# A change to a kernel

A Trainium2 kernel in raw Bass. Each change is traced through the code before it is run; then its result is given, and at the end why.

## The inputs

From the reference program:

~~~python
D_MODEL = 2048
BATCH = 1
SEQ = 256
DEPTH = 1
Q_BLOCK = 128
ROPE_THETA = 10000.0
NORM_EPS = 1e-6
MLA_HEADS = 8
MLA_NOPE_DIM = 128
MLA_ROPE_DIM = 64
MLA_V_DIM = 128
MLA_Q_LORA = 512
MLA_KV_LORA = 256
MLA_OUT = MLA_HEADS * MLA_V_DIM
DIFF_HEADS = 4
DIFF_HEAD_DIM = 128
DIFF_V_DIM = 2 * DIFF_HEAD_DIM
DIFF_W = DIFF_HEADS * 2 * DIFF_HEAD_DIM
DIFF_OUT = DIFF_HEADS * DIFF_V_DIM
MIX_WIDTH = MLA_OUT + DIFF_OUT
IN_SPLITS = (MLA_Q_LORA, MLA_KV_LORA, MLA_ROPE_DIM, DIFF_W, DIFF_W, DIFF_W)
IN_WIDTH = sum(IN_SPLITS)
MEM_TOKENS = 256
X_HEADS = 4
X_HEAD_DIM = 128
X_WIDTH = X_HEADS * X_HEAD_DIM
FFN_HIDDEN = int(math.ceil(8 * D_MODEL / 3 / 256) * 256)
PLE_DIM = 256
HEAD_DIM = 128
ATTN_HEADS = 8
RET_HEADS = 8
ATTN_WIDTH = ATTN_HEADS * HEAD_DIM
RET_WIDTH = RET_HEADS * HEAD_DIM
MIX_WIDTH_2 = ATTN_WIDTH + RET_WIDTH
IN_COLS = 3 * ATTN_WIDTH + 4 * RET_WIDTH
D_FF = -(-(8 * D_MODEL) // (3 * 256)) * 256
MOBA_BLOCK = 256
MOBA_TOPK = 3
MOBA_Q_CHUNK = 32
def setup_inputs(seed=0):
    out = dict(first_inputs(seed))
    for name, value in second_inputs(seed + 1).items():
        if name != "x":
            out[name + "_2"] = value
    return out
def setup_inputs(seed=0):
    import zlib
    import numpy as np
    out = dict(_drawn_inputs(seed))
    spreads = {}
    factors = {'g_q_lat': 8.0,
     'g_kv_lat': 8.0,
     'g_diff_sub': 3.783,
     'g_xattn': 8.0,
     'g_mem': 8.0,
     'g_ffn': 3.384,
     'q_norm_2': 8.0,
     'k_norm_2': 8.0,
     'g_ret_2': 2.997,
     'g_ple_2': 22.25,
     'b_ple_gate_2': 200.0}
    for name, (base, spread) in spreads.items():
        noise = np.random.default_rng([zlib.crc32(name.encode()), seed]).standard_normal(out[name].shape)
        drawn = base * np.exp(spread * noise) if base else spread * noise
        out[name] = __import__('jax').numpy.asarray(drawn.astype(out[name].dtype))
    for name, factor in factors.items():
        out[name] = (out[name] * factor).astype(out[name].dtype)
    return out
~~~

## The kernel

This version passes the check below. Parts that the changes do not touch are left out, as marked.

~~~python
from contextlib import ExitStack, contextmanager
import numpy as np
import concourse.bass as bass
from concourse import mybir
F32 = mybir.dt.float32
F32R = mybir.dt.float32r
I32 = mybir.dt.int32
ALU = mybir.AluOpType
ACT = mybir.ActivationFunctionType
AX = mybir.AxisListType
P = 128
T = 256
TT = T // P
# ... lines 14 to 17 left out
UK = 2
UE = UK * NB
RING = 4
MLA_H, NOPE, ROPE, Q_LAT, KV_LAT = 8, 128, 64, 512, 256
# ... lines 22 to 32 left out
BCOLS = CB * T
VECTORS = (("g_mix", KC), ("g_q_lat", Q_LAT // P), ("g_kv_lat", KV_LAT // P), ("g_xattn", KC), ("g_mem", KC),
# ... lines 35 to 40 left out
VN = sum(n for _, n in VECTORS)
# ... lines 42 to 49 left out
U_IN = (Q_LAT + 512 + 3 * 1024) // NB * (KC // UK)
U_UQ = 3 * (Q_LAT // P // UK)
U_UKV = 4 * (KV_LAT // P // UK)
U_X = KC // UK
U_RES = D // NB * (KC // UK)
U_XO = D // NB * (CB // UK)
U_MLP = 2 * sum(GROUPS) * (KC // UK) + sum(D // NB * g * CB // UK for g in GROUPS)
U_IN2 = 14 * (KC // UK)
U_PLE = D // NB * (PLE // P // UK)
# ... lines 59 to 67 left out
    def add(self, n=1):
        self.fixed += n
        return self.value()
# ... lines 71 to 92 left out
def nth(n, kinds):
    return sum(kind in kinds for kind, _ in JOBS[:n + 1])
# ... lines 95 to 99 left out
def two_blocks(nc: bass.Bass, stream, x_in, vectors, consts, tables, positions, out):
    with ExitStack() as ctx:
# ... lines 102 to 113 left out
        heads = sb("heads", [P, 14 * BCOLS])
        tmp_a = sb("tmp_a", [P, BCOLS])
# ... lines 116 to 123 left out
        r_aux = heads[:, 54 * T:55 * T + TT]
# ... lines 125 to 141 left out
        block_taken = sem("block_taken")
        rows_ready = sem("rows_ready")
        squares_ready = sem("squares_ready")
# ... lines 145 to 170 left out
        def chunks(t, first, n=CB):
            return t[:, first * T:(first + n) * T]
# ... lines 173 to 183 left out
        cos_n, sin_n = tab[:, 2 * T:3 * T], tab[:, 3 * T:4 * T]
        probs = (tmp_a, tmp_b, tmp_d)
        both_pt = pt[:, :, :].rearrange("p a b -> p (a b)")
        DQ, DK, DV, QN, QR, KN, MV, KR = 0, 8, 16, 24, 32, 36, 44, 52
# ... lines 188 to 190 left out
        NU = KC // UK
# ... lines 192 to 195 left out
        def _(sp):
# ... lines 197 to 219 left out
        def _(pool):
# ... lines 221 to 226 left out
        def _(pe):
            units, blocks, operands, seen, tiles, means, rotated, spreads = (Tally() for _ in range(8))
            job = [0]
            norm, mix = (norm_hi, norm_lo), (mix_hi, mix_lo)
# ... lines 231 to 234 left out
            def one_block(n_units, act, k0=0, token_major=False, need=None, mid=None, mid_at=5):
                mids = mid if isinstance(mid, dict) else {mid_at: mid} if mid else {}
                act_hi, act_lo = act
                blocks.add()
                slot = (blocks.fixed - 1) % 2
                if blocks.fixed > 2:
                    pe.wait_ge(block_taken, blocks.value(2))
                for ki in range(n_units):
                    units.add()
                    s = (units.fixed - 1) % RING
                    pe.wait_ge(raw_read, unit_split())
                    if need:
                        pe.wait_ge(*need(ki))
                    for c in range(TT if token_major else CB):
                        for kk in range(UK):
                            k = k0 + ki * UK + kk
                            clear = ki == 0 and kk == 0 and (token_major or c % 2 == 0)
                            if token_major:
                                order = ((w_hi, act_hi), (w_lo, act_hi), (w_hi, act_lo))
                            else:
                                order = ((w_hi, act_hi), (w_hi, act_lo), (w_lo, act_hi))
                            for i, (w, a) in enumerate(order):
                                if token_major:
                                    last = pe.matmul(acc[:, slot, c * NB:(c + 1) * NB],
                                                     a[:, k * T + c * P:k * T + (c + 1) * P],
                                                     w[:, s, kk * NB:(kk + 1) * NB], start=clear and i == 0,
                                                     stop=ki == n_units - 1, skip_group_check=True)
                                else:
                                    last = pe.matmul(acc[:, slot, c * T:(c + 1) * T],
                                                     w[:, s, kk * NB + c * P:kk * NB + (c + 1) * P],
                                                     a[:, k * T:(k + 1) * T], start=clear and i == 0,
                                                     stop=ki == n_units - 1, skip_group_check=True)
                    last.then_inc(w_used, 1)
                    if ki in mids:
                        mids[ki]()
# ... lines 270 to 327 left out
            def operand_need(base):
                return lambda ki: (operand_ready, base + ki * UK // CB + 1)
            def residual(n_units, act, need=None, mid=None, peel=False):
                if mid or peel:
                    one_block(n_units, act, need=need, mid=mid)
                    one_block(n_units, act)
                with turns(pe, NBD // 2 - bool(mid or peel), {units: 2 * n_units, blocks: 2}):
                    for _ in range(2):
                        one_block(n_units, act, need=None if mid or peel else need)
            def mlp(need):
                for g, n in enumerate(GROUPS):
                    if g == 0:
                        one_block(NU, norm, need=need, mid=added_sums())
                        one_block(NU, norm)
                    with turns(pe, n - (g == 0), {units: 2 * NU, blocks: 2}):
                        one_block(NU, norm)
                        one_block(NU, norm)
                    down = operand_need(operands.fixed)
                    operands.add(n)
                    nd = n * CB // UK
                    with turns(pe, NBD // 2, {units: 2 * nd, blocks: 2}):
                        for _ in range(2):
                            one_block(nd, mix, need=down)
            def scores(n):
# ... lines 352 to 366 left out
                for comp in range(2 if kind == "diff" else 1):
                    parts = {"diff": [(DQ + 2 * h + comp, DK + 2 * h + comp)],
                             "mla": [(QN + h, KN + h), (QR + h // 2, KR + h % 2)],
                             "cross": [(XQ + h, XK + h)], "moba": [(AQ + h, AK + h)]}[kind]
                    for t in range(TT):
                        width = (t + 1) * P if kind == "moba" else T
                        for i, (q, k) in enumerate(parts):
                            at = (comp * TT + t) * T
                            last = pe.matmul(acc[:, slot, at:at + width],
                                             heads[:, q * T + t * P:q * T + (t + 1) * P],
                                             heads[:, k * T:k * T + width], start=t == 0 and i == 0,
                                             stop=i == len(parts) - 1, skip_group_check=True)
                last.then_inc(scores_done, 1)
            def transposes(n):
                kind, h = JOBS[n]
                if kind == "ret":
                    return
                pe.wait_ge(probs_ready, nth(n, SOFT))
                if n >= 2 and nth(n - 2, SOFT):
                    pe.wait_ge(probsT_ready, nth(n - 2, SOFT))
                means_read()
                prob = probs[n % 3]
                for kk in range(TT):
                    for t in range(kk if kind == "moba" else 0, TT):
                        last = pe.transpose(pt[:, n % 2, kk * T + t * P:kk * T + (t + 1) * P],
                                            prob[:, t * T + kk * P:t * T + (kk + 1) * P], ident)
                last.then_inc(trans_done, 1)
                transposed[0] = n
            def values(n):
                kind, h = JOBS[n]
                if kind == "ret":
                    pe.wait_ge(decayed_ready, nth(n, ("ret",)))
                else:
                    pe.wait_ge(probsT_ready, nth(n, SOFT))
                released(n - 2)
                means_read()
                prob_t = tmp_c[:, n % 2 * 2 * T:(n % 2 + 1) * 2 * T]
                first, width, wide = {"diff": (DV, 8 * P, 2), "mla": (MV, 8 * P, 1), "cross": (XV, 4 * P, 1),
                                      "ret": (RV, 8 * P, 1), "moba": (AV, 8 * P, 1)}[kind]
                for e in range(wide):
                    for kk in range(TT):
                        q0 = kk * P if kind in ("ret", "moba") else 0
                        v = first * T + kk * width + (h * wide + e) * P
                        last = pe.matmul(po[:, n % 2, e * T + q0:(e + 1) * T], heads[:, v:v + P],
                                         prob_t[:, kk * T + q0:(kk + 1) * T], start=kk == 0 and e == 0,
                                         stop=kk == TT - 1, skip_group_check=True)
                last.then_inc(head_done, 1)
                job[0] = n + 1
            def first_scores():
                assert slot_of(job[0]) == blocks.fixed % 2
                pe.wait_ge(block_taken, blocks.fixed - 1)
                pe.wait_ge(heads_ready, rotated.fixed)
                scores(job[0])
            def attend(n_jobs, at=None, after=None, started=False):
                n0 = job[0]
                pe.wait_ge(block_taken, blocks.fixed)
                for i in range(n_jobs + 3):
                    if started <= i < n_jobs:
                        scores(n0 + i)
                    if at and i in at:
                        at[i]()
                    if 2 <= i < n_jobs + 2:
                        transposes(n0 + i - 2)
                    for n in outputs_at(n0, n_jobs, i):
                        values(n)
                    if after and i in after:
                        after[i]()
            pe.wait_ge(lam_ready, 1)
            pe.matmul(po[:, 1, 0:2], ones[:, :], lam[:, 0:2], start=True, stop=True).then_inc(sums_done, 1)
            one_block(NU, norm, need=operand_need(0), mid=added_sums(True))
            one_block(NU, norm, mid=tile_sums(Q_LAT // P))
            one_block(NU, norm, mid=tile_sums(KV_LAT // P, True))
            one_block(NU, norm)
# ... lines 440 to 449 stand in the diff
            attend(len(FIRST_JOBS), {7: lambda: head_sums(chunks(heads, DK, 8), 2), 9: spread}, started=True)
            one_block(NU, norm, need=lambda ki: (raw_read, AT_MEM + ki * UK // CB + 1),
                      mid=added_sums(True, chunks(heads, DV)))
            one_block(NU, norm, token_major=True)
            operands.add(1)
            pe.wait_ge(operand_ready, operands.fixed)
            pe.wait_ge(head_split, MLA_H)
            residual(NU, mix)
            one_block(NU, norm, need=operand_need(operands.fixed), mid=added_sums())
            operands.add(NBD)
            attend(len(CROSS_JOBS))
            residual(CB // UK, mix, need=lambda ki: (head_split, MLA_H + UK * (ki + 1)))
            need = operand_need(operands.fixed)
            operands.add(NBD)
            mlp(need)
            def both_sums():
                token_sums(tmp_c, CB, (sums_ready, seen.add(2 * NBD)), both=True)
                token_sums(tmp_b, CB, bank=1, both=True)
            one_block(NU, norm, need=operand_need(operands.fixed), mid=both_sums, mid_at=3)
            operands.add(NBD)
            for b in range(1, 5):
                one_block(NU, norm, token_major=b == 4, mid={1: lambda: head_sums(tmp_b), 3: spread})
            one_block(NU, norm, token_major=True)
            with turns(pe, 2, {units: 2 * NU, blocks: 2}):
                one_block(NU, norm)
                one_block(NU, norm)
            rotated.add(ROTATED_SECOND)
            one_block(NU, norm)
            one_block(NU, norm)
            one_block(NU, norm, token_major=True)
            one_block(NU, norm, token_major=True, mid=first_scores)
            def embedding():
                pe.wait_ge(exp_ready, nth(len(JOBS), SOFT))
                one_block(1, norm, need=lambda ki: (raw_read, AT_P + N_MEM + N_DECAY + N_P))
            last_step = len(SECOND_JOBS) + 2
            attend(len(SECOND_JOBS), {5: lambda: head_sums(chunks(heads, RK)), 7: spread,
                                      9: lambda: head_sums(chunks(heads, RK + 4)), 11: spread},
                   {last_step - 2: embedding, last_step - 1: embedding, last_step: embedding}, started=True)
            embedding()
            operands.add(2)
            pe.wait_ge(operand_ready, operands.fixed)
            pe.wait_ge(head_split, nth(len(JOBS), SPLIT))
            residual(NU, mix, peel=True)
            need = operand_need(operands.fixed)
            operands.add(NBD)
            mlp(need)
            residual(NU, norm, need=operand_need(operands.fixed), mid=added_sums())
            assert units.fixed == UNITS
        @block.scalar
        def _(act):
            raws, units, taken, rows, means, nmaxs = (Tally() for _ in range(6))
            job = [0]
            def take_raw():
                raws.add()
                at = raws.fixed - 1
                turn = at // RING + 1
                if raws.turn is not None:
                    turn = raws.turn * (raws.per // RING) + turn
                act.wait_ge(raw_landed[at % RING], turn * 16)
                return raw[:, at % RING, :]
            def split(n):
                for _ in range(n):
                    if units.turn is None and units.fixed == UNITS:
                        return
                    src = take_raw()
                    units.add()
                    if units.fixed > RING:
                        act.wait_ge(w_used, units.value(RING))
                    act.activation(w_hi[:, (units.fixed - 1) % RING, :], src, ACT.Copy).then_inc(w_hi_ready, 1)
# ... lines 519 to 525 left out
            def wait_taken(n=1):
                act.wait_ge(block_taken, taken.add(n))
# ... lines 528 to 534 left out
            def squares(src, dst=tmp_a[:, :]):
                act.activation(dst, src, ACT.Square).then_inc(squares_ready, 1)
            def swap(half):
                for a in range(0, P, 2 * half):
                    act.activation(tmp_b[a:a + half, :], tmp_a[a + half:a + 2 * half, :], ACT.Copy)
                    last = act.activation(tmp_b[a + half:a + 2 * half, :], tmp_a[a:a + half, :], ACT.Copy)
# ... lines 541 to 545 left out
            def residual(n_units, name, peel=0):
# ... lines 547 to 549 left out
                with turns(act, (NBD - peel) // 2, {units: 2 * n_units, raws: 2 * n_units, taken: 2}) as i:
# ... lines 551 to 553 left out
            def mlp(last_gain):
                def pair(i, first=False):
# ... lines 556 to 560 left out
                    act.activation(tmp_b[:, :], tmp_a[:, :], ACT.Sigmoid).then_inc(func_ready, 1)
                    split(NU)
                    taken.add()
                    wait_rows()
                    act.activation(block_of(mix_hi, i), tmp_b[:, :], ACT.Copy).then_inc(hi_ready, 1)
                for g, n in enumerate(GROUPS):
                    nd = n * CB // UK
# ... lines 568 to 570 left out
                    with turns(act, n - first, {units: 2 * NU, raws: 2 * NU, taken: 2, rows: 1}) as i:
                        pair(i + first)
                    if g < len(GROUPS) - 1:
                        with turns(act, NBD // 2, {units: 2 * nd, raws: 2 * nd, taken: 2}):
                            split(2 * nd)
                            taken.add(2)
# ... lines 577 to 618 left out
                act.wait_ge(head_done, n + 1)
                if kind == "diff":
                    act.activation(chunks(heads, DQ + 2 * h, 2), po[:, n % 2, :], ACT.Copy).then_inc(kept_ready, 1)
                elif kind == "ret":
                    act.activation(chunks(heads, RQ + h, 1), po[:, n % 2, 0:T], ACT.Copy).then_inc(kept_ready, 1)
                else:
                    act.activation(chunks(mix_hi, h, 1), po[:, n % 2, 0:T], ACT.Copy).then_inc(hi_ready, 1)
            def attend(n_jobs, at=None, started=False):
                n0 = job[0]
                for i in range(n_jobs + 3):
                    if 2 <= i < n_jobs + 2:
                        copy_transposed(n0 + i - 2)
                    if started <= i < n_jobs:
                        exps(n0 + i)
                    for n in outputs_at(n0, n_jobs, i):
                        keep(n)
                    if at and i in at:
                        at[i]()
                job[0] += n_jobs
            def head_squares(src, dst, kept):
                act.wait_ge(kept_ready, kept)
                act.activation(dst, src, ACT.Square).then_inc(tile_squares, 1)
            def wait_scaled():
                act.wait_ge(ms_ready, means.add())
            def head_hi(first, src, wait=wait_scaled):
                wait()
                act.activation(chunks(mix_hi, first, src.shape[1] // T), src, ACT.Copy).then_inc(kept_hi_ready, 1)
            act.wait_ge(vec_landed, 16)
            def start_hi(b):
                act.wait_ge(x_landed[b], 16)
                hi_gained(block_of(x, b), norm_hi, b, "g_mix")
            def start_squares(b):
                if b:
                    act.wait_ge(sums_ready, b)
                squares(block_of(x, b))
            for b in range(2):
                start_hi(b)
                split(2)
            for b in range(NBD):
                if b < 2:
                    start_hi(b + 2)
                start_squares(b)
                split(1)
            wait_rows()
            act.activation(lam[:, 2:4], lam[:, 2:4], ACT.Exp).then_inc(func_ready, 1)
            split(2)
            roots(r_main[:, :])
            split(2)
            wait_taken()
            act.activation(tmp_c[:, :], tmp_a[:, :], ACT.Square).then_inc(tile_squares, 1)
            hi_gained(tmp_a, mix_hi, 0, "g_q_lat")
            split(4)
            wait_rows()
            act.activation(tab[:, :], tab[:, :], ACT.Sin).then_inc(func_ready, 1)
            split(2)
            roots(r_aux[:, 0:T])
            split(2)
            wait_taken()
            act.activation(tmp_c[:, 0:2 * T], tmp_a[:, 0:2 * T], ACT.Square).then_inc(tile_squares, 1)
            for c in range(KV_LAT // P):
                last = act.activation(chunks(mix_hi, CB + c, 1), chunks(tmp_a, c, 1), ACT.Copy,
                                      scale=gain("g_kv_lat", c))
            last.then_inc(hi_ready, 1)
            split_with_root(r_kv[:, :])
            wait_taken()
            swap(P // 2)
            for _ in range(3):
# ... lines 686 to 698 stand in the diff
            def memory(m):
                src = take_raw()
                if m == 0:
                    wait_rows()
                else:
                    act.wait_ge(sums_ready, NBD + m)
                squares(src, chunks(heads, DV + CB))
                hi_gained(src, norm_hi, m, "g_mem")
            attend(len(FIRST_JOBS), {
                6: lambda: head_squares(chunks(heads, DQ, 8), chunks(heads, DK, 8), DIFF_H),
                7: lambda: roots(r_head[:, :]),
                10: lambda: head_hi(8, chunks(heads, DQ, 8)),
                11: lambda: memory(0), 12: lambda: memory(1), 13: lambda: memory(2), 14: lambda: memory(3)},
                   started=True)
            split_with_root(r_aux[:, :])
            taken.add(2)
            split(NU)
            residual(NU, "g_xattn")
            split_with_root(r_main[:, 0:T])
            taken.add()
            attend(len(CROSS_JOBS))
            residual(CB // UK, "g_ffn")
            mlp(None)
            split(4)
            roots(r_aux[:, :])
            split(2)
            means.add()
            wait_rows()
            act.activation(r_main[:, :], r_main[:, :], ACT.Sqrt).then_inc(root_ready, 1)
            split(2)
            for b in range(4):
                wait_taken()
                act.activation(tmp_b[:, :], tmp_a[:, :], ACT.Square).then_inc(tile_squares, 1)
                split(2)
                roots(r_head[:, :])
                split(2)
                wait_scaled()
                swap(P // 2)
                split(4)
            taken.add(2)
            split(NU)
            with turns(act, 4, {units: NU, raws: NU, taken: 1}):
                split(NU)
                wait_taken()
                swap(P // 2)
            for b in range(2):
                split(NU)
                wait_taken()
                act.activation(tmp_b[:, :], tmp_a[:, :], ACT.Sigmoid).then_inc(func_ready, 1)
            split(2 * NU)
            taken.add(2 + NBD)
            def embedding():
                src = take_raw()
                act.activation(norm_hi[:, 0:2 * T], src[:, 0:2 * T], ACT.Copy).then_inc(hi_ready, 1)
            raws.add(N_DECAY)
            ret_kept = DIFF_H + 4
            attend(len(SECOND_JOBS), {
                4: lambda: head_squares(chunks(heads, RQ), chunks(heads, RK), ret_kept),
                5: lambda: roots(r_head[:, :]),
                8: lambda: (means.add(), head_hi(8, chunks(heads, RQ), wait_rows),
                            head_squares(chunks(heads, RQ + 4), chunks(heads, RK + 4), ret_kept + 4)),
                9: lambda: roots(r_head[:, :]),
                12: lambda: (means.add(), head_hi(12, chunks(heads, RQ + 4), wait_rows)),
                13: embedding, 17: lambda: split(1), 18: lambda: split(1)}, started=True)
            split(2)
            residual(NU, "g_ffn_2")
            mlp("g_ple_2")
            for b in range(NBD):
# ... lines 767 to 771 left out
                for c in range(CB):
                    last = act.activation(chunks(tmp_b, c, 1), chunks(tmp_a, c, 1), ACT.Sigmoid,
# ... lines 774 to 777 left out
        def _(dve):
            (raws, units, ends, taken, his, squared, added, sums, roots_n, swaps, funcs, rows, own,
             kept_his, means) = (Tally() for _ in range(15))
# ... lines 781 to 787 left out
            def split(n):
                for _ in range(n):
                    if units.turn is None and units.fixed == UNITS:
                        return
                    src = next_raw()
                    dve.wait_ge(w_hi_ready, units.add())
                    s = (units.fixed - 1) % RING
                    dve.tensor_tensor(w_lo[:, s, :], src, w_hi[:, s, :].bitcast(F32), ALU.subtract)\
                        .then_inc(raw_read, 1)
            def block_end(n_units):
                dve.wait_ge(w_used, ends.add(n_units))
                taken.add()
                return acc[:, (taken.fixed - 1) % 2, :]
            def took(ins):
                ins.then_inc(block_taken, 1)
                dve.wait_ge(block_taken, taken.value())
            def take_scaled(n_units, dst, r):
                src = block_end(n_units)
                took(dve.tensor_tensor(by_chunk(dst), by_chunk(src), over_chunks(r[:, 0:T]), ALU.mult))
# ... lines 807 to 843 left out
            def add_squares(src=tmp_a, dst=tmp_c):
# ... lines 845 to 861 left out
            def rotate(dst, cos, sin):
                dve.wait_ge(swap_ready, swaps.add())
                dve.tensor_tensor(by_chunk(dst), by_chunk(tmp_a[:, :]), over_chunks(cos), ALU.mult)
                link(dve.tensor_tensor(by_chunk(tmp_b[:, :]), by_chunk(tmp_b[:, :]), over_chunks(sin), ALU.mult))
                dve.tensor_tensor(dst, dst, tmp_b[:, :], ALU.add).then_inc(heads_ready, 1)
# ... lines 867 to 873 left out
            def residual(n_units, name):
                clear_sums(tmp_c)
                with turns(dve, NBD // 2, {units: 2 * n_units, raws: 2 * n_units, ends: 2 * n_units, taken: 2,
# ... lines 877 to 880 left out
            def mlp(last_gain):
                def pair(i, first=False):
# ... lines 883 to 886 left out
                    take_scaled(NU, tmp_a[:, :], r_main)
                    split(NU)
                    dve.wait_ge(func_ready, funcs.add())
                    link(dve.tensor_tensor(tmp_a[:, :], tmp_a[:, :], tmp_b[:, :], ALU.mult))
                    take_scaled(NU, tmp_b[:, :], r_main)
                    dve.tensor_tensor(tmp_b[:, :], tmp_b[:, :], tmp_a[:, :], ALU.mult).then_inc(rows_ready, 1)
                    dve.wait_ge(rows_ready, rows.add())
                    low(block_of(mix_lo, i), tmp_b[:, :], block_of(mix_hi, i))
                for g, n in enumerate(GROUPS):
                    nd = n * CB // UK
# ... lines 897 to 899 left out
                    with turns(dve, n - first, {units: 2 * NU, raws: 2 * NU, ends: 2 * NU, taken: 2, funcs: 1,
                                                own: 1, rows: 1, his: 1}) as i:
                        pair(i + first)
                    if g < len(GROUPS) - 1:
                        with turns(dve, NBD // 2, {units: 2 * nd, raws: 2 * nd, ends: 2 * nd, taken: 2}) as i:
# ... lines 905 to 909 left out
                    else:
                        clear_sums(tmp_c, tmp_b)
                        with turns(dve, NBD // 2, {units: 2 * nd, raws: 2 * nd, ends: 2 * nd, taken: 2, squared: 4,
# ... lines 913 to 1024 left out
            dve.tensor_tensor(vec[:, VCOL["g_both"]:VCOL["g_both"] + KC], vec[:, VCOL["g_final"]:VCOL["g_final"] + KC],
                              vec[:, VCOL["g_mix_2"]:VCOL["g_mix_2"] + KC], ALU.mult)
            for b in range(2):
                low_gained(block_of(x, b), (norm_hi, norm_lo), b, "g_mix")
                split(2)
            for b in range(NBD):
                if b < 2:
                    low_gained(block_of(x, b + 2), (norm_hi, norm_lo), b + 2, "g_mix")
                add_squares()
                split(1)
            dve.wait_ge(sums_done, sums.add())
            dve.tensor_copy(lam[:, 2:4], po[:, 1, 0:2]).then_inc(rows_ready, 1)
            dve.wait_ge(rows_ready, rows.add())
            dve.wait_ge(con_landed, 32)
            pos, angle, turn_n = heads[:, 0:T], heads[:, BCOLS:2 * BCOLS], heads[:, 2 * BCOLS:3 * BCOLS]
            link(dve.tensor_copy(pos, tmp_b[:, 0:T].bitcast(I32)))
            for i in range(4):
                last = dve.tensor_scalar(chunks(angle, i, 1), pos, con[:, C_FREQ + i // 2:C_FREQ + i // 2 + 1], None,
                                         ALU.mult)
            link(last)
            dve.wait_ge(func_ready, funcs.add())
            link(dve.tensor_tensor(lam[:, 0:1], lam[:, 3:4], lam[:, 2:3], ALU.subtract))
            link(dve.tensor_scalar(lam[:, 0:1], lam[:, 0:1], -LAMBDA_INIT, None, ALU.add))
            split(2)
            token_norm(r_main, D, True)
            split(2)
            take_scaled(NU, tmp_a[:, :], r_main)
            low_gained(tmp_a, (mix_hi, mix_lo), 0, "g_q_lat")
            for i in range(4):
                last = dve.tensor_scalar(chunks(turn_n, i, 1), chunks(angle, i, 1), 1.0 / (2 * np.pi),
                                         0.25 if i % 2 == 0 else 0.0, ALU.mult, ALU.add)
            link(last)
            link(dve.tensor_scalar(turn_n, turn_n, ROUNDER, None, ALU.add))
            split(1)
            link(dve.tensor_scalar(turn_n, turn_n, -ROUNDER, None, ALU.add))
            for part in TWO_PI_PARTS:
                split(1)
                link(dve.scalar_tensor_tensor(out=angle, in0=turn_n, scalar=-part, in1=angle, op0=ALU.mult,
                                              op1=ALU.add))
            for i in (0, 2):
                last = dve.tensor_scalar(chunks(angle, i, 1), chunks(angle, i, 1), float(np.pi / 2), None, ALU.add)
            link(last)
            dve.tensor_scalar(tab[:, :], angle, PI_IN, -PI_IN, ALU.min, ALU.max).then_inc(rows_ready, 1)
            rows.add()
            split(2)
            token_norm(r_aux, Q_LAT)
            split(2)
            dve.wait_ge(func_ready, funcs.add())
            for i, s in enumerate((sin_w, sin_n)):
                last = dve.tensor_scalar(s, s, con[:, C_FREQ + 2 + i:C_FREQ + 3 + i], None, ALU.mult)
            link(last)
            take_scaled(NU, tmp_a[:, :], r_main)
            low_gained(tmp_a, (mix_hi, mix_lo), 0, "g_kv_lat", n=KV_LAT // P, first=CB)
            link(dve.tensor_tensor(chunks(tmp_a, 2, 2), chunks(tmp_a, 2, 2), chunks(tab, 2, 2), ALU.mult))
            for half in range(2):
                rows_ = slice(half * P // 2, (half + 1) * P // 2)
                last = dve.tensor_tensor(chunks(heads, KR + half, 1)[rows_, :], chunks(tmp_a, 2, 1)[rows_, :],
                                         chunks(tmp_a, 3, 1)[rows_, :], ALU.add)
            last.then_inc(heads_ready, 1)
            split_with_norm(r_kv, KV_LAT, True)
            take_scaled(NU, tmp_a[:, :], r_main)
            rotate(chunks(heads, DQ), cos_w, sin_w)
            for b in range(1, 4):
                split(NU)
                take_scaled(NU, tmp_a[:, :], r_main)
                rotate(chunks(heads, DQ + b * CB), cos_w, sin_w)
# ... lines 1091 to 1105 stand in the diff
            maxima(0)
            split(2)
            normalise(0)
            split(2)
            take_token_major(NU, DV, 8 * P, 1, r_main)
            mem_sums, mem_squares = chunks(heads, DV), chunks(heads, DV + CB)
            def clear_memory_sums():
                dve.memset(mem_sums, 0.0).then_inc(rows_ready, 1)
                dve.wait_ge(rows_ready, rows.add())
            def memory(m):
                src = next_raw()
                add_squares(mem_squares, mem_sums)
                low_gained(src, (norm_hi, norm_lo), m, "g_mem", done=raw_read)
            attend(len(FIRST_JOBS), {
                7: lambda: head_mean_squares(2 * P, EPS_DIFF),
                8: lambda: head_inverses(1.0 - LAMBDA_INIT),
                9: diff_scale,
                11: lambda: (kept_low(8, chunks(heads, DQ, 8)), clear_memory_sums()),
                12: lambda: memory(0), 13: lambda: memory(1), 14: lambda: memory(2), 15: lambda: memory(3)}, started=True)
            split_with_norm(r_aux, D, True)
            take_scaled(NU, chunks(heads, XK), r_aux)
            split(NU)
            take_token_major(NU, XV, 4 * P, 0, r_aux)
            residual(NU, "g_xattn")
            split_with_norm(r_main, D)
            take_scaled(NU, chunks(heads, XQ), r_main)
            attend(len(CROSS_JOBS))
            residual(CB // UK, "g_ffn")
            mlp(None)
            split(4)
            token_norm(r_aux, D, True)
            dve.wait_ge(sums_done, sums.add())
            dve.tensor_scalar(r_main[:, :], po[:, 1, 0:T + TT], 1.0 / D, None, ALU.mult).then_inc(ms_ready, 1)
            means.add()
            link(dve.tensor_tensor(r_kv[:, :], r_aux[:, :], r_aux[:, :], ALU.mult))
            link(dve.tensor_tensor(r_main[:, :], r_main[:, :], r_kv[:, :], ALU.mult))
            dve.tensor_scalar(r_main[:, :], r_main[:, :], EPS, None, ALU.add).then_inc(rows_ready, 1)
            dve.wait_ge(rows_ready, rows.add())
            split(2)
            root_ready_of(r_main[:, :])
            link(dve.tensor_tensor(r_main[:, :], r_main[:, :], r_aux[:, :], ALU.mult))
            split(2)
            take_scaled(NU, tmp_a[:, :], r_main)
            dve.wait_ge(tab_landed, 16)
            for b in range(4):
                split(2)
                head_mean_squares(P, EPS)
                split(1)
                head_inverses()
                split(1)
                dve.wait_ge(sums_done, sums.add())
                scaled(dve.scalar_tensor_tensor(out=tmp_a[:, :], in0=tmp_a[:, :],
                                                scalar=gain("q_norm_2" if b < 2 else "k_norm_2", 0), in1=both_pt,
                                                op0=ALU.mult, op1=ALU.mult))
                split(2)
                rotate(chunks(heads, AQ + b * CB), cos_w, sin_w)
                split(2)
                if b < 3:
                    take_scaled(NU, tmp_a[:, :], r_main)
            for b in range(2):
                take_token_major(NU, AV, 8 * P, b, r_main)
                for c in range(KC // 2 * b, KC // 2 * (b + 1)):
                    xs = chunks(x, c, 1)
                    dve.scalar_tensor_tensor(out=xs, in0=xs, scalar=gain("g_final", c), in1=r_aux[:, 0:T],
                                             op0=ALU.mult, op1=ALU.mult)
                if b == 0:
                    split(NU)
            with turns(dve, 2, {units: 2 * NU, raws: 2 * NU, ends: 2 * NU, taken: 2, swaps: 2, own: 2}) as i:
                for j in range(2):
                    split(NU)
                    take_scaled(NU, tmp_a[:, :], r_main)
                    rotate(block_of(heads, i * 2 + (RQ // CB + j)), cos_n, sin_n)
            for b in range(2):
                split(NU)
                take_scaled(NU, tmp_a[:, :], r_main)
                dve.wait_ge(func_ready, funcs.add())
                dve.tensor_tensor(chunks(heads, RG + b * CB), tmp_a[:, :], tmp_b[:, :], ALU.mult)\
                    .then_inc(heads_ready, 1)
            split(NU)
            take_token_major(NU, RV, 8 * P, 0, r_main)
            split(NU)
            maxima(job[0])
            take_token_major(NU, RV, 8 * P, 1, r_main)
            def embedding_low():
                src = next_raw()
                low(norm_lo[:, 0:2 * T], src[:, 0:2 * T], norm_hi[:, 0:2 * T], raw_read)
            def embedding(b):
                split(1)
                took(dve.tensor_copy(block_of(heads, PP // CB + b), block_end(1)))
            attend(len(SECOND_JOBS), {
                5: lambda: head_mean_squares(P, EPS),
                6: head_inverses,
                7: lambda: ret_scale(0),
                9: lambda: (kept_low(8, chunks(heads, RQ)), head_mean_squares(P, EPS)),
                10: head_inverses,
                11: lambda: ret_scale(1),
                13: lambda: kept_low(12, chunks(heads, RQ + 4)), 14: embedding_low,
                17: lambda: embedding(0), 18: lambda: embedding(1), 19: lambda: embedding(2)}, started=True)
            embedding(3)
            residual(NU, "g_ffn_2")
            mlp("g_ple_2")
            for b in range(NBD):
                if b == 0:
                    split_with_norm(r_main, D)
                else:
                    split(NU)
                take_scaled(NU, tmp_a[:, :], r_main)
                dve.wait_ge(func_ready, funcs.add())
                link(dve.tensor_tensor(tmp_b[:, :], tmp_b[:, :], block_of(heads, b), ALU.mult))
                dve.tensor_tensor(block_of(x, b), block_of(x, b), tmp_b[:, :], ALU.add).then_inc(out_ready, 1)
            assert units.fixed == UNITS and raws.fixed == RAWS
def weight_units(w, columns=None):
    if columns is not None:
        w = w[:, columns]
    k, n = w.shape
    return w.reshape(k // P // UK, UK, P, n // NB, NB).transpose(3, 0, 2, 1, 4).reshape(-1, P, UE)
def chunked(a):
    t, f = a.shape
    return a.T.reshape(f // P, P, t).transpose(1, 0, 2).reshape(P, -1)
def mlp_units(gate, up, down):
    parts, b0 = [], 0
    for n in GROUPS:
        g = weight_units(gate[:, b0 * NB:(b0 + n) * NB]).reshape(n, -1, P, UE)
        u = weight_units(up[:, b0 * NB:(b0 + n) * NB]).reshape(n, -1, P, UE)
        parts += [part for pair in zip(g, u) for part in pair]
        parts.append(weight_units(down[b0 * NB:(b0 + n) * NB]))
        b0 += n
    return parts
def by_head(start, heads, stride, first, width):
    return np.concatenate([start + h * stride + first + np.arange(width) for h in range(heads)])
def decays():
    gamma = 1.0 - 2.0 ** (-5.0 - np.arange(R_H))
    rel = np.arange(T)[None, :] - np.arange(T)[:, None]
    d = np.where(rel >= 0, gamma[:, None, None] ** np.maximum(rel, 0), 0.0) * P ** -0.5
    return d.reshape(R_H // 2, 2, TT, P, T).transpose(0, 3, 1, 2, 4).reshape(R_H // 2, P, UE).astype(np.float32)
def stream_of(a):
    rope0 = Q_LAT + KV_LAT
    rope = rope0 + np.arange(ROPE)
    partner = rope0 + (np.arange(ROPE) + ROPE // 2) % ROPE
    in_cols = np.concatenate([np.arange(rope0), rope, rope, partner, partner,
                              np.arange(rope0 + ROPE, rope0 + ROPE + 3 * 1024)])
    uq_cols = np.concatenate([by_head(0, MLA_H, NOPE + ROPE, 0, NOPE), by_head(0, MLA_H, NOPE + ROPE, NOPE, ROPE)])
    ukv_cols = np.concatenate([by_head(0, MLA_H, 2 * P, 0, P), by_head(0, MLA_H, 2 * P, P, P)])
    ukv = a["w_ukv"][0][:, ukv_cols]
# ... lines 1250 to 1256 stand in the diff
             weight_units(a["w_in_2"][0], in2_cols), weight_units(a["w_ple_proj_2"][0]), weight_units(a["w_o_2"][0]),
             *mlp_units(a["w_gate_2"][0], a["w_up_2"][0], a["w_down_2"][0]),
             weight_units(a["w_ple_gate_2"][0])]
    w = np.concatenate(parts)
    assert len(w) == UNITS
    mem = chunked(a["mem"][0]).reshape(P, N_MEM, UE).transpose(1, 0, 2)
    p = chunked(a["p_2"][0, 0])
    p = np.concatenate([p, p], axis=1)[None]
    return np.concatenate([w[:AT_MEM], mem, w[AT_MEM:AT_DECAY], decays(), p, w[AT_DECAY:]])
def vectors_of(a):
    return np.concatenate([np.asarray(a[name]).reshape(n, P).T for name, n in VECTORS], axis=1)
def frequencies(dim):
    return THETA ** -(np.arange(0, dim, 2) / dim)
def constants():
    con = np.zeros((P, C_N), np.float32)
    con[:, C_IDENT:C_IDENT + P] = np.eye(P)
    con[:, C_MASK:C_MASK + P] = np.where(np.arange(P)[None, :] > np.arange(P)[:, None], NEG, 0.0)
    p = np.arange(P)
    con[:, C_FREQ] = frequencies(P)[p % (P // 2)]
    con[:, C_FREQ + 1] = frequencies(ROPE)[p % (ROPE // 2)]
    con[:, C_FREQ + 2] = np.where(p < P // 2, -1.0, 1.0)
    con[:, C_FREQ + 3] = np.where(p % ROPE < ROPE // 2, -1.0, 1.0)
    return con
def second_tables():
    sign = np.where(np.arange(P) < P // 2, -1.0, 1.0)[:, None]
    out = []
    for freq in (frequencies(P), THETA ** -np.linspace(0.0, 1.0, P // 2)):
        freq = freq.astype(np.float32)[np.arange(P) % (P // 2)][:, None]
        angle = (np.arange(T, dtype=np.float32)[None, :] * freq).astype(np.float64)
        out += [np.cos(angle), sign * np.sin(angle)]
    return np.concatenate(out, axis=1).astype(np.float32)
def kernel(**inputs):
    import concourse.bacc as bacc
    from concourse.bass_utils import run_bass_kernel_spmd
    a = {name: np.asarray(value) for name, value in inputs.items()}
    arrays = {
        "stream": stream_of(a), "x_in": chunked(a["x"][0]), "vectors": vectors_of(a), "consts": constants(),
        "tables": second_tables(), "positions": a["positions"][0],
    }
    nc = bacc.Bacc("TRN2", target_bir_lowering=False, num_devices=1)
    aps = []
    for name, value in arrays.items():
        arrays[name] = value = np.ascontiguousarray(value)
        aps.append(nc.dram_tensor(name, value.shape, mybir.dt.from_np(value.dtype), kind="ExternalInput").ap())
    out = nc.dram_tensor("out", (P, KC * T), F32, kind="ExternalOutput").ap()
    two_blocks(nc, *aps, out)
    got = run_bass_kernel_spmd(nc, [arrays], core_ids=[0]).results[0]["out"]
    return np.ascontiguousarray(got.reshape(P, KC, T).transpose(2, 1, 0).reshape(1, T, D))
~~~

## The check

Each version is built for the chip and then run in the instruction-level simulator with its race detector on. The run must end, and the outputs must be finite and agree with the reference within bounds. A version can fail by a data race, a semaphore race, a deadlock, NaN or inf, wrong values, a read of memory that it has not written, or a refusal by the build. The simulator fills memory that was never written with NaN and refuses most reads of bytes that still belong to an earlier tile.

## Change 1, to the kernel above

~~~diff
--- before.py
+++ after.py
@@ -440,10 +440,11 @@
             one_block(NU, norm)
             one_block(NU, norm)
             operands.add(NBD + 2)
-            for _ in range(3):
+            for _ in range(2):
                 one_block(Q_LAT // P // UK, mix, need=lambda ki: (operand_ready, NBD + 2))
             for i in range(4):
                 one_block(1, mix, k0=CB, token_major=i >= 2)
+            one_block(Q_LAT // P // UK, mix)
             rotated.add(ROTATED_FIRST)
             one_block(NU, norm, token_major=True)
             one_block(NU, norm, token_major=True, mid=first_scores, mid_at=3)
@@ -686,13 +687,13 @@
                 split(NU)
                 wait_taken()
                 swap(P // 2)
-            split(4)
-            taken.add(2)
+            split(4 + 4)
+            taken.add(6)
             split(2)
             wait_taken()
             swap(ROPE // 2)
-            split(4 + NU)
-            taken.add(6)
+            split(NU)
+            taken.add(2)
             split(4)
             exps(0)
             split(4)
@@ -1091,15 +1092,15 @@
             for b in range(2):
                 split(2)
                 take_scaled(2, chunks(heads, QN + b * CB), r_aux)
-            split(2)
-            take_scaled(2, tmp_a[:, :], r_aux)
-            rotate(chunks(heads, QR), cos_n, sin_n)
             for b in range(2):
                 split(1)
                 take_scaled(1, chunks(heads, KN + b * CB), r_kv)
             for b in range(2):
                 split(1)
                 take_token_major(1, MV, 8 * P, b, r_kv)
+            split(2)
+            take_scaled(2, tmp_a[:, :], r_aux)
+            rotate(chunks(heads, QR), cos_n, sin_n)
             split(NU)
             take_token_major(NU, DV, 8 * P, 0, r_main)
             split(4)
@@ -1250,7 +1251,9 @@
     w_in = weight_units(a["w_in"][0], in_cols)
     values = len(w_in) - 2 * (KC // UK)
     in2_cols = np.concatenate([np.arange(3 * 1024 + 2048), 6 * 1024 + np.arange(1024), 5 * 1024 + np.arange(1024)])
-    parts = [w_in[:values], weight_units(a["w_uq"][0], uq_cols), weight_units(ukv), w_in[values:],
+    w_uq = weight_units(a["w_uq"][0], uq_cols)
+    rotated = len(w_uq) * 2 // 3
+    parts = [w_in[:values], w_uq[:rotated], weight_units(ukv), w_uq[rotated:], w_in[values:],
              weight_units(a["w_xk"][0]), weight_units(a["w_xv"][0]), weight_units(a["w_out"][0]),
              weight_units(a["w_xq"][0]), weight_units(a["w_xo"][0]),
              *mlp_units(a["w_gate"][0], a["w_up"][0], a["w_down"][0]),
~~~

### Trace

1. Hunks in order.
 - PE: the third `Q_LAT` block moves behind the four `k0=CB` blocks and loses its `need`; touches acc slots, w ring, `mix`, `operand_ready`.
 - ACT: `split(4)/taken.add(2)` becomes `split(4 + 4)/taken.add(6)`, and the later pair shrinks to `split(NU)/taken.add(2)`; touches `w_used`, `block_taken`, `tmp_a`, `tmp_b`.
 - DVE: the QR take and `rotate` move behind KN and MV; touches `r_aux`, `tmp_a`, `tmp_b`, `heads`, `heads_ready`.
 - Host: the last third of `w_uq` is placed behind `ukv`.

2. Do the four sequences agree? `weight_units` puts column blocks outermost. `U_UQ = 3 * (4 // 2)` gives 6 units, so `rotated = 6 * 2 // 3 = 4`, exactly two column blocks. Stream: uq0 (2 units), uq1 (2), ukv0..3 (1 each), uq2 (2), then `w_in[values:]`. PE runs 2, 2, 1, 1, 1, 1, 2 units. DVE runs `split(2)`/take 2 twice, `split(1)`/take 1 four times, then `split(2)`/take 2. Token-major is `i >= 2` on PE, which are MV's two blocks on DVE. All four match, and `len(parts)` keeps its total, so the memory insertion at `AT_MEM` stays put.

3. ACT counts. Let B be `taken` before the region. Old: 2, then a wait at B+3, then 6: B+9. New: 6, a wait at B+7, then 2: B+9. QR is the seventh block taken, so `wait_taken()` meets its increment. Units: old 4+2+4+NU, new 8+2+NU; equal. `wait_taken` sits after both QR units have been split, so DVE's `split(2)` can obtain them.

4. Could `split(4 + 4)` stall? ACT's unit u waits for `w_used` of u-4 and for raw data. Those depend on PE and DVE work on earlier units. During these six blocks DVE takes QN, KN and MV with no `swap_ready` wait among the printed lines. At QR, DVE takes, `took` raises `block_taken`, ACT passes B+7 and swaps, and `rotate` passes `swap_ready`. No cycle appears. `take_token_major`'s body is left out, but its printed calls and arguments are unchanged.

5. PSUM slots: seven blocks before and after, so parity at `first_scores` is unchanged and its assert sees the same `blocks.fixed`. Each block waits for `block_taken` of the block two earlier; uq2 therefore waits for the first MV block's take. Feature-major clears at c 0 and 2, once in each two-chunk pair; this is unchanged for uq2.

6. The dropped `need`: can uq2 read `mix` too early? uq0 and uq1 already wait `operand_ready >= NBD + 2` on this same PE queue, and that count covers both low/high operands. Can the q-latent chunks 0..3 be overwritten before uq2? The kv gain writes `first=CB` on DVE and the ACT gain precedes all of these. The next printed `mix_hi` writers are `keep` and `head_hi` in `attend`; `keep` waits `head_done`, which PE raises after uq2.

7. Does `r_aux` survive? It is `heads` chunk 54 through the first columns of chunk 55. KN fills 36..43, MV (two token tiles of 1024 columns) fills 44..51, KR 52..53. Nothing reaches 54. `cos_n, sin_n` are in `tab`, which no moved line writes.

8. `tmp_a`/`tmp_b` hazards. The QR take overwrites `tmp_a` after DVE has passed the preceding swap's `swap_ready` inside the last DK `rotate`. ACT's `swap(ROPE // 2)` overwrites `tmp_b` after B+7, raised by a DVE instruction behind that rotate's reads on a FIFO engine. Afterwards, `exps(0)` writes `probs[0]`, which is `tmp_a`. Is it ordered after the moved rotate? The body of `exps` is left out; on DVE, `maxima(0)` stands behind rotate, DV's first take and `split(4)`. Moreover job 0's scores on PE wait `heads_ready` for the whole `rotated` count before issuing, so scores cannot exist before the QR rotate has finished.

9. Heads readiness for scores: QR's rotation still increments `heads_ready` once, keeping the count behind `ROTATED_FIRST`, and PE's `rotated.add` follows uq2. KN's takes are covered by `pe.wait_ge(block_taken, blocks.fixed - 1)`, which demands DV's first block, later than KN, MV and QR. DVE reaches that rotate without needing anything from the second DV block, so `first_scores` at unit 3 is satisfiable.

10. Weighing: no fault followed from the printed lines; the reorder is consistent in stream, PE, ACT and DVE. The riskiest access is QR's late use of `tmp_a`/`tmp_b` right before job 0's probabilities go into `tmp_a`; it is closed by `pe.wait_ge(heads_ready, rotated.fixed)` ahead of the scores. The forecast is a pass.

Verdict before the run: it passes the check (chance of passing: 93 in 100).

### Result

The version passed the check.

## Why change 1 passed

A near version failed with a data race:

~~~text
RaceCondition: Single-core race (core 0)
WRITE(x) without proper synchronization with prior op READ(x) which is Activation instruction #228, but this WRITE is only synchronized with Activation instructions through #227.
Prior Instruction I-14082 : ACT Activation out=[dt.float32@tmp_a_set:[[1024, 128], [1, 1024]]] in=[dt.float32@x_set:R[Activation_tmp_14080][[4096, 128], [1, 1024]], 0, 1, 0] func=ActivationFunctionType.Square  update:S[squares_ready]++1
[cut]
~~~

From that version to this one:

~~~diff
--- before.py
+++ after.py
@@ -694,5 +694,5 @@
             swap(ROPE // 2)
             split(NU)
-            taken.add(1)
+            taken.add(2)
             split(4)
             exps(0)
~~~

The easiest place to break is the ACT engine's own count of taken blocks. ACT waits on `block_taken` at values from `taken`, and blocks it does not wait for must still be counted. QR's take was third of the seven blocks in the region and is now seventh. `taken.add(6)` covers QN, KN and MV, `wait_taken()` meets QR at B+7, and `taken.add(2)` covers the two DV blocks. That gives B+9, as the old 2, 1 and 6 did.

The near version has `taken.add(1)` there, so ACT stands at B+8 and each later ACT `wait_taken` asks for one block too few. A later wait is then met before the take it should stand for. The message shows an ACT `Square` reading `x` at a register-held offset into `tmp_a`, while a `WRITE(x)` is ordered only through Activation #227, not #228. Likely this is the looped squares of a later residual or mlp pass running one block ahead of the DVE's update of `x`; the message is cut before the writer, and those loop bodies are left out. The rule comes from the code: an absolute wait value holds only if every skipped increment is counted. The simulator's pass settles nothing about the chip.

The trace in hindsight. Step 3 decided it: B+7 for QR and B+9 at the end, both recounted as right, and the B+9 total is what the near version breaks by one. One sentence is false: step 2 says that `len(parts)` keeps its total, but `parts` gains one entry, because `w_uq` now enters as two slices; what stays the same is the number of units, `len(w)`, so the step's conclusion stands. Step 10 ranked the reuse of `tmp_a` and `tmp_b` highest, while the near run fails on the count. Step 8 rested on the left-out body of `exps`, step 4 on that of `take_token_major`, and steps 8 and 9 on the unprinted value of `ROTATED_FIRST`. The pass settles those doubts for the simulator's check.

To carry over. When blocks are reordered across engines that share an absolute semaphore count, recount on each engine both the value at every wait and the total after the moved region, including blocks that the engine only counts.
